# A change to a kernel

A Trainium2 kernel in raw Bass. Each change is traced through the code before it is run; then its result is given, and at the end why.

## The inputs

From the reference program:

~~~python
D_MODEL = 1024
BATCH = 1
SEQ = 256
DEPTH = 2
ROPE_THETA = 10000.0
NORM_EPS = 1e-6
NEG_INF = -1e30
FORCED_SCORE = 1e4
MLSTM_HEADS = 4
MLSTM_DH = D_MODEL // 8
MLSTM_W = MLSTM_HEADS * MLSTM_DH
MLSTM_CHUNK = 64
MLSTM_CONV = 4
MLSTM_GATE_CAP = 15.0
MOBA_HEADS = 4
MOBA_DH = D_MODEL // 8
MOBA_W = MOBA_HEADS * MOBA_DH
MOBA_BLOCK = 256
MOBA_TOPK = 3
MOBA_QCHUNK = 16
EVEN_SPLITS = (2 * MLSTM_W, 3 * MLSTM_W, 4 * MLSTM_W, 4 * MLSTM_W + 2 * MLSTM_HEADS,
               4 * MLSTM_W + 2 * MLSTM_HEADS + MOBA_W, 4 * MLSTM_W + 2 * MLSTM_HEADS + 2 * MOBA_W)
EVEN_IN = 4 * MLSTM_W + 2 * MLSTM_HEADS + 3 * MOBA_W
NSA_HEADS = 8
NSA_GROUPS = 2
NSA_REP = NSA_HEADS // NSA_GROUPS
NSA_DH = D_MODEL // 8
NSA_W = NSA_HEADS * NSA_DH
NSA_KV_W = NSA_GROUPS * NSA_DH
CMP_LEN = 32
CMP_STRIDE = 16
CMP_HIDDEN = 256
SEL_BLOCK = 64
SEL_TOPN = 8
WINDOW = 512
NSA_QCHUNK = 32
ODD_IN = NSA_W + 6 * NSA_KV_W + 3 * NSA_HEADS
MOE_GROUPS = 4
MOE_EXPERTS_PER_GROUP = 4
~~~

The reference program's inputs, by name, type and shape:

~~~text
x: float32 [1, 256, 1024]
mix_norm_0: float32 [1024]
w_in_0: float32 [1024, 3592]
mlstm_conv_0: float32 [4, 1024]
mlstm_gate_b_0: float32 [8]
mlstm_head_norm_0: float32 [512]
w_out_0: float32 [1024, 1024]
ffn_norm_0: float32 [1024]
router_group_0: float32 [1024, 4]
router_group_b_0: float32 [4]
router_expert_0: float32 [1024, 16]
router_expert_b_0: float32 [16]
moe_w1_0: float32 [16, 1024, 256]
moe_w3_0: float32 [16, 1024, 256]
moe_w2_0: float32 [16, 256, 1024]
mix_norm_1: float32 [1024]
w_in_1: float32 [1024, 2584]
nsa_cmp_pos_1: float32 [2, 32, 128]
nsa_cmp_k1_1: float32 [4096, 256]
nsa_cmp_k2_1: float32 [256, 128]
nsa_cmp_v1_1: float32 [4096, 256]
nsa_cmp_v2_1: float32 [256, 128]
w_out_1: float32 [1024, 1024]
ffn_norm_1: float32 [1024]
router_group_1: float32 [1024, 4]
router_group_b_1: float32 [4]
router_expert_1: float32 [1024, 16]
router_expert_b_1: float32 [16]
moe_w1_1: float32 [16, 1024, 256]
moe_w3_1: float32 [16, 1024, 256]
moe_w2_1: float32 [16, 256, 1024]
final_norm: float32 [1024]
~~~

## The kernel

This version passes the check below. Parts that the changes do not touch are left out, as marked.

~~~python
import concourse.bass as bass
from concourse import mybir
from contextlib import ExitStack
P = 128
T = 256
TT = T // P
D = 1024
KD = D // P
DH = 128
SCALE = float(DH) ** -0.5
EPS = 1e-6
NEG = -1e30
MH = 4
GATE_CAP = 15.0
CONV = 4
NG, REP, NH = 2, 4, 8
CMP_LEN, CMP_STRIDE, CMP_HID = 32, 16, 256
NCMP = (T - CMP_LEN) // CMP_STRIDE + 1
QUARTER = P // 4
GROUPS, PER_GROUP = 4, 4
EXPERTS = GROUPS * PER_GROUP
HID = D // 4
CAP = 64
LOGITS = GROUPS + EXPERTS
NSLOT = 12
SLOT = 2048
PAIRS = EXPERTS // 2
PAIR_LOADS = 6
S2 = 2 * CAP
BANK = 512
ARENA = 16640
# ... lines 32 to 38 stand in the diff
    _at += _n
NCONST = _at
N_FIRST = CONST_COLS["ones"][0]
class Jobs:
    def __init__(self, filled, emptied):
        self.filled_sem, self.emptied_sem = filled, emptied
        self.n_filled, self.n_emptied = [0] * 8, [0] * 8
        self.last = [None] * 8
        self.at = {}
        self.next = 0
    def plan(self, name, emptied=None, bank=None):
# ... lines 50 to 53 left out
        if emptied is None:
            self.n_emptied[bank] += 1
            emptied = (self.emptied_sem[bank], self.n_emptied[bank])
        self.at[name] = dict(bank=bank, filled=(self.filled_sem[bank], self.n_filled[bank]), emptied=emptied,
                             before=self.last[bank])
        self.last[bank] = emptied
def hybrid_kernel(nc, A, out):
# ... lines 61 to 65 left out
    AX = mybir.AxisListType.X
    ds = bass.ds
    ctx = ExitStack()
    with ctx:
# ... lines 70 to 91 left out
        def C(name, rows=P):
            a, n = CONST_COLS[name]
            return const[0:rows, a:a + n]
        ident = C("ident")
# ... lines 96 to 117 left out
        rope_raw = view(8 * T, (8, T))
# ... lines 119 to 126 left out
        acols = view(16, (4, MH))
# ... lines 128 to 140 left out
        posm = view(TT * EXPERTS, (TT, EXPERTS))
# ... lines 142 to 156 left out
        q_raw = view(NH * T, (NH, T))
        kk_raw = view(4 * T, (4, T))
# ... lines 159 to 166 left out
        vcmp = view(NG * DH, parts=NCMP)
# ... lines 168 to 184 left out
        vec_step, act_step, pool_step = sem("vec_step"), sem("act_step"), sem("pool_step")
# ... lines 186 to 199 left out
        gates_ready, pads_zeroed, gelu_done, pc_exp_in, pc_exp_out, pc_ready = (
            sem("gates_ready"), sem("pads_zeroed"), sem("gelu_done"), sem("pc_exp_in"), sem("pc_exp_out"),
# ... lines 202 to 222 left out
        W0 = MH * DH
        Z0 = ([("qk", i, 256 * i) for i in range(4)]
              + [("vm", i, 2 * W0 + 256 * i) for i in range(2)]
              + [("rope", i, 4 * W0 + 2 * MH + 256 * i) for i in range(4)]
              + [("om", i, 3 * W0 + 256 * i) for i in range(2)]
              + [("vb", i, 6 * W0 + 2 * MH + 256 * i) for i in range(2)])
        QW, KW = NH * DH, NG * DH
        Z1 = ([("cmp", 0, QW), ("cmp", 1, QW + KW)]
              + [("rope", i, 256 * i) for i in range(4)]
              + [("rope", 4, QW + 2 * KW), ("rope", 5, QW + 4 * KW)]
              + [("vsw", 0, QW + 3 * KW), ("vsw", 1, QW + 5 * KW)])
        N_Z0, N_Z1, N_MOE = len(Z0), len(Z1), 3 * EXPERTS
# ... lines 235 to 244 left out
            return n % NSLOT
        def loads_before(n):
            return n // NSLOT
        jobs = Jobs(bank_filled, bank_emptied)
        def plan_norm(n):
            for j in range(4):
                jobs.plan(("x", n, j))
        def plan_out(layer):
            for i in range(4):
# ... lines 254 to 267 stand in the diff
            elif kind == "mN":
                jobs.plan((kind, *i), emptied=(lstm_sq, i[0] + 1))
            else:
                jobs.plan((kind, *i) if i else kind)
        plan_out(0)
        def plan_moe(layer):
            n = 1 + 2 * layer
            for j in range(4):
                jobs.plan(("x", n, j), bank=j)
            jobs.plan(("part", layer), bank=2)
            jobs.plan(("logits", layer), bank=3)
            jobs.plan(("pos", layer), bank=2)
            jobs.next = 0
# ... lines 281 to 293 stand in the diff
            else:
                jobs.plan((kind, *i) if i else kind)
        for i in range(4):
            jobs.plan(("cT", i))
        for hd in range(NH + 1):
            if hd + 1 < NH:
                jobs.plan(("aS", 1, 2 * hd + 2))
                jobs.plan(("aS", 1, 2 * hd + 3))
            if hd < NH:
                jobs.plan(("aT", 1, 2 * hd))
                jobs.plan(("aT", 1, 2 * hd + 1))
            if hd >= 1:
                jobs.plan(("aO", 1, hd - 1))
# ... lines 307 to 311 left out
        def open_bank(pe, name):
            if jobs.at[name]["before"] is not None:
                pe.wait_ge(*jobs.at[name]["before"])
            return bank(name)
        def fill(ins, name):
            ins.then_inc(jobs.at[name]["filled"][0], 1)
        def wait_filled(eng, name):
            eng.wait_ge(*jobs.at[name]["filled"])
            return bank(name)
        def emptied(ins, name):
            ins.then_inc(jobs.at[name]["emptied"][0], 1)
        def wait_emptied(eng, name):
            eng.wait_ge(*jobs.at[name]["emptied"])
        def mm(o, lhsT, rhs, first=True, last=True):
            return nc.tensor.matmul(o, lhsT, rhs, start=first, stop=last)
        def flip(o, i):
            n = i.shape[0]
            return nc.tensor.transpose(o, i, ident[0:n, 0:n])
# ... lines 330 to 349 left out
        def _(sp):
# ... lines 351 to 357 left out
            def load(n, dst, src):
                sp.dma_start(dst, src).then_inc(slot_loaded[slot_of(n)], 16)
            def wait_used(n):
# ... lines 361 to 375 left out
                elif name == "cmp":
                    if i % 4 < 3:
                        sp.wait_ge(cmp_used, 3 * (i // 4) + i % 4 + 1)
                    else:
                        sp.wait_ge(*jobs.at[("cmp1", i // 4)]["filled"])
# ... lines 381 to 397 left out
            def pair_loads(layer, n, pair):
                for c in range(PAIR_LOADS):
# ... lines 400 to 402 left out
                    dst = ring[:, slot_of(n + c):slot_of(n + c) + 1, :]
                    if k == KD:
                        src = w.rearrange("e (p k) n -> p e (k n)", k=k)[:, ds(e, 1), :]
                    else:
                        src = w.rearrange("e (k p) n -> p e k n", k=k)[:, ds(e, 1), :, :]
                        dst = dst.rearrange("p e (k n) -> p e k n", k=k)
                    yield c, dst, src
            def load_moe(layer):
# ... lines 411 to 423 left out
                with sp.If(nx > 0):
                    sp.wait_ge(y_filled, PAIRS * (layer + 1))
                    with sp.Fori(0, nx) as r:
                        with sp.Fori(0, PAIRS) as pair:
                            sp.wait_ge(more_pe[layer], (r * PAIRS + pair) * MORE_STEPS + 1)
                            for c, dst, src in pair_loads(layer, n0, pair):
                                sp.dma_start(dst, src).then_inc(more_loaded[layer], 16)
# ... lines 431 to 445 left out
            for i in range(N_Z0):
# ... lines 447 to 451 left out
                if i == N_Z0 - 3:
                    for dst, src in small + small2:
                        sp.dma_start(dst, src).then_inc(small_loaded, 16)
# ... lines 455 to 477 left out
        def _(pool):
            steps = [0]
            def step(ins):
                steps[0] += 1
                ins.then_inc(pool_step, 1)
                pool.wait_ge(pool_step, steps[0])
            nc.gpsimd.memset(v_ext[:, :, :, DH:DH + 1], 1.0).then_inc(ones_set, 1)
# ... lines 485 to 494 left out
                nc.gpsimd.tensor_tensor(rstd[:, n, :], rstd[:, n, :], C("power")[:, 0:TT], ALU.pow)\
                    .then_inc(rstd_ready, 1)
            def rope(layer, i, raw, cosd):
# ... lines 498 to 507 left out
            nc.gpsimd.tensor_scalar(gate_bias[:, :], gate_bias[:, :], 1.0 / GATE_CAP, 1.0, ALU.mult,
                                    ALU.mult).then_inc(bias_scaled, 1)
# ... lines 510 to 514 left out
            nc.gpsimd.tensor_tensor(small0[:, 4, :], small0[:, 3, :], C("power"), ALU.pow).then_inc(lstm_rstd, 1)
# ... lines 516 to 518 left out
            for i in range(2):
                wait_emptied(pool, ("z", 0, [k for k, z in enumerate(Z0) if z[0] == "om"][i]))
                o = og[:, :, 256 * i:256 * i + 256]
                g = head_gain[:, 256 * i:256 * i + 256].unsqueeze(1).to_broadcast([P, TT, 256])
                nc.gpsimd.tensor_tensor(o, o, g, ALU.mult).then_inc(og_ready, 1)
# ... lines 524 to 554 left out
            for kv in range(2):
                nc.gpsimd.memset(blocks[kv][:, :, NG * NCMP:QUARTER], 0.0).then_inc(pads_zeroed, 1)
            for i in range(6):
                raw = q_raw[:, 2 * i:2 * i + 2, :] if i < 4 else kk_raw[:, 2 * i - 8:2 * i - 6, :]
# ... lines 559 to 566 left out
        def _(act):
            steps = [0]
            def step(ins):
                steps[0] += 1
                ins.then_inc(act_step, 1)
                act.wait_ge(act_step, steps[0])
# ... lines 573 to 622 left out
            b = wait_filled(act, "gate0")
# ... lines 624 to 628 left out
            wait_emptied(act, "gate0")
# ... lines 630 to 664 left out
            def lstm_num(hd):
                b = wait_filled(act, ("mN", hd))
# ... lines 667 to 755 left out
            def copy_raw(i):
                dst = q_raw[:, 2 * i:2 * i + 2, :] if i < 4 else kk_raw[:, 2 * i - 8:2 * i - 6, :]
# ... lines 758 to 763 left out
            for kv in range(2):
                b = wait_filled(act, ("fold", kv))
                nc.scalar.activation(gelu_t[kv].rearrange("p a b -> p (a b)"), b[:, 0:2 * NG * NCMP],
                                     ACT.Gelu_apprx_tanh).then_inc(gelu_done, 1)
# ... lines 768 to 776 left out
            b = wait_filled(act, "gate1")
            emptied(nc.scalar.activation(gates.rearrange("p t h c -> p (t h c)"), b[:, 0:TT * 3 * NH], ACT.Sigmoid),
                    "gate1")
# ... lines 780 to 783 left out
            for i in range(4):
                copy_out(pcT[i], ("cT", i), lambda b: b[0:NCMP, :])
            for hd in range(NH + 1):
# ... lines 787 to 789 left out
                if hd < NH:
                    copy_out(probsT1[2 * hd % 4], ("aT", 1, 2 * hd), lambda b: b[:, 0:384])
                if hd >= 1:
                    copy_out(yT[:, hd - 1, :], ("aO", 1, hd - 1), lambda b: b[:, 0:T])
# ... lines 794 to 796 left out
        def _(vec):
            steps = [0]
            def step(ins):
                steps[0] += 1
                ins.then_inc(vec_step, 1)
                vec.wait_ge(vec_step, steps[0])
            V = nc.vector
            def norm(n):
                vec.wait_ge(rstd_ready, n + 1)
                V.tensor_scalar(hs[:, 1, :], h[:, 1, :], rstd[:, n, 1:2], None, ALU.mult).then_inc(hsV_ready, 1)
                for j in (0, 2):
                    b = wait_filled(vec, ("x", n, j))
                    if n == 0 and j == 0:
                        vec.wait_ge(params_loaded, 16 * N_PARAMS)
                    if n == 1 and j == 0:
                        vec.wait_ge(small_loaded, 16 * N_SMALL)
                    for k in (2 * j, 2 * j + 1):
# ... lines 814 to 826 stand in the diff
                else:
                    dst = q_rot[:, 2 * i:2 * i + 2, :] if i < 4 else kk_rot[:, 2 * i - 8:2 * i - 6, :]
                V.tensor_tensor(dst.rearrange("p a b -> p (a b)"), sn, rope_cos[i % 2], ALU.add).then_inc(rope_ready, 1)
            def scores(layer, u):
                k, r = useq(layer, u), u % NPROB
                b = wait_filled(vec, ("aS", layer, u))
                if u >= NPROB:
                    vec.wait_ge(*jobs.at[("aT", layer, u - NPROB)]["filled"])
                for t, (a, z) in enumerate(((0, 128), (128, 384))):
                    ins = V.tensor_tensor_reduce(out=probs[r][:, a:z], in0=b[:, a:z], in1=C("mask_ts")[:, a:z],
                                                 scale=1.0, scalar=-3e38, op0=ALU.add, op1=ALU.max,
                                                 accum_out=amax[:, r, t:t + 1])
                emptied(ins, ("aS", layer, u))
                wait_emptied(vec, ("aS", layer, u))
                V.tensor_scalar(abias[:, r, :], amax[:, r, :], -SCALE, None, ALU.mult).then_inc(abias_ready, 1)
# ... lines 842 to 847 left out
            emptied(V.tensor_copy(cols[:, :], b[:, 0:96]), "cols")
            wait_emptied(vec, "cols")
            for i in range(4):
                if i == 2:
# ... lines 852 to 854 left out
                    step(V.tensor_tensor_scan(neg_f, one_row, rows0[1][:, T:2 * T], 0.0, ALU.mult, ALU.add))
                    step(V.scalar_tensor_tensor(out=a_row, in0=rows0[0][:, 0:T], scalar=GATE_CAP, in1=neg_f,
                                                op0=ALU.mult, op1=ALU.add))
# ... lines 858 to 860 left out
                if i == 3:
                    b = wait_filled(vec, "acols")
                    emptied(V.tensor_copy(acols.rearrange("p a b -> p (a b)"), b[:, 0:16]), "acols")
                    wait_emptied(vec, "acols")
                vec.wait_ge(conv_seeded, i + 1)
                b = bank(("z", 0, i))
                for j in range(CONV - 2, -1, -1):
                    s = CONV - 1 - j
                    for k in (2 * i, 2 * i + 1):
                        a = (k - 2 * i) * T
                        ins = V.scalar_tensor_tensor(out=qkT[:, k, s:T], in0=b[:, a:a + T - s],
                                                     scalar=cols[:, j * 8 + k:j * 8 + k + 1], in1=qkT[:, k, s:T],
                                                     op0=ALU.mult, op1=ALU.add)
                        if j:
                            ins.then_inc(vec_step, 1)
                            steps[0] += 1
                    if j:
                        vec.wait_ge(vec_step, steps[0])
                emptied(ins, ("z", 0, i))
            def lstm_arg(hd):
                b = wait_filled(vec, ("mB", hd // 2))
                a = (hd % 2) * T
                V.scalar_tensor_tensor(out=arg[hd % 2][:, 0:T], in0=C("mask_sT"), scalar=acols[:, 0, hd:hd + 1],
                                       in1=b[:, a:a + T], op0=ALU.add, op1=ALU.subtract)
                V.scalar_tensor_tensor(out=arg[hd % 2][:, T:384], in0=C("mask_sT")[:, 0:P],
                                       scalar=acols[:, 1, hd:hd + 1], in1=b[:, a + P:a + T],
                                       op0=ALU.add, op1=ALU.subtract).then_inc(arg_ready, 1)
            def lstm_weights(hd):
                b = wait_filled(vec, ("mS", hd))
                vec.wait_ge(decay_ready, hd + 1)
                if hd >= 2:
                    vec.wait_ge(*jobs.at[("mN", hd - 2)]["filled"])
                emptied(V.scalar_tensor_tensor(out=lstm_pT[hd % 2], in0=b[:, 0:384], scalar=SCALE, in1=arg[hd % 2],
                                               op0=ALU.mult, op1=ALU.mult), ("mS", hd))
            for hd in (0, 2):
                lstm_arg(hd)
                lstm_arg(hd + 1)
                lstm_weights(hd)
                lstm_weights(hd + 1)
            vec.wait_ge(lstm_sq, MH)
            den = num[:, :, :, DH]
            th = [small0[:, i, :].rearrange("p (t h) -> p t h", t=TT) for i in range(8)]
            step(V.scalar_tensor_tensor(out=th[1], in0=den, scalar=-1.0, in1=den, op0=ALU.mult, op1=ALU.max))
            step(V.tensor_tensor(th[1], th[1], acols[:, 2:4, :], ALU.max))
            step(V.reciprocal(small0[:, 2, :], small0[:, 1, :]))
# ... lines 906 to 912 stand in the diff
                sums(0, u)
                sums(0, u + 1)
            vec.wait_ge(lstm_rstd, 1)
            step(V.tensor_tensor(small0[:, 5, :], small0[:, 4, :], small0[:, 2, :], ALU.mult))
            vec.wait_ge(og_ready, 2)
            for hd in range(MH):
                for t in range(TT):
                    o = og[:, t, hd * DH:(hd + 1) * DH]
                    ins = V.scalar_tensor_tensor(out=o, in0=num[:, t, hd, 0:DH],
                                                 scalar=small0[:, 5, t * MH + hd:t * MH + hd + 1], in1=o,
                                                 op0=ALU.mult, op1=ALU.mult)
                if hd % 2:
                    ins.then_inc(lstm_y, 1)
            b = wait_filled(vec, ("yt", 0))
            emptied(V.tensor_copy(yT[:, 0:2, :].rearrange("p a b -> p (a b)"), b), ("yt", 0))
            def add_out(layer):
                for i in range(4):
                    b = wait_filled(vec, ("o", layer, i))
                    piece = h[:, i // 2, (i % 2) * BANK:(i % 2 + 1) * BANK]
                    V.tensor_tensor(piece, b, piece, ALU.add).then_inc(h_updated, 1)
            add_out(0)
            def moe(layer):
# ... lines 935 to 937 left out
                def wide(a, n):
                    return a.unsqueeze(2).to_broadcast([P, TT, n])
                gl, el = lg[:, :, 0:GROUPS], lg[:, :, GROUPS:LOGITS]
                desc = C("desc").unsqueeze(1).to_broadcast([P, TT, EXPERTS])
                b = wait_filled(vec, ("logits", layer))
                bias = router_b[layer][:, :].unsqueeze(1).to_broadcast([P, TT, LOGITS])
                emptied(V.tensor_tensor(lg, b[:, 0:TT * LOGITS].rearrange("p (t n) -> p t n", t=TT), bias, ALU.add),
# ... lines 945 to 947 left out
                def first_of_max(hot, vals, mx, n, tmp):
                    step(V.tensor_reduce(mx, vals, AX, ALU.max))
                    step(V.tensor_tensor(tmp, vals, wide(mx, n), ALU.is_equal))
                    step(V.tensor_tensor(tmp, tmp, desc[:, :, EXPERTS - n:EXPERTS], ALU.mult))
                    step(V.tensor_reduce(wm, tmp, AX, ALU.max))
                    step(V.tensor_tensor(hot, tmp, wide(wm, n), ALU.is_equal))
                first_of_max(g4[0], gl, gmax, GROUPS, g4[2])
                V.tensor_tensor(g4[1], gl, wide(gmax, GROUPS), ALU.subtract).then_inc(r_exp_in, 1)
                step(V.tensor_scalar(g4[2], g4[0], 1.0, -NEG, ALU.subtract, ALU.mult))
                pen = g4[2].unsqueeze(3).to_broadcast([P, TT, GROUPS, PER_GROUP])
                for t in range(TT):
                    ins = V.tensor_tensor(e16[0][:, t, :].rearrange("p (g x) -> p g x", g=GROUPS),
                                          el[:, t, :].rearrange("p (g x) -> p g x", g=GROUPS), pen[:, t], ALU.add)
                step(ins)
                first_of_max(e16[1], e16[0], m1, EXPERTS, e16[4])
                step(V.scalar_tensor_tensor(out=e16[0], in0=e16[1], scalar=2 * NEG, in1=e16[0],
                                            op0=ALU.mult, op1=ALU.add))
                first_of_max(e16[2], e16[0], m2, EXPERTS, e16[4])
                V.tensor_tensor(sel, e16[1], e16[2], ALU.add).then_inc(sel_ready, 1)
                V.tensor_tensor(dif, m2, m1, ALU.subtract).then_inc(r_exp_in, 1)
                b = wait_filled(vec, ("pos", layer))
                step(V.scalar_tensor_tensor(out=posm, in0=b[:, 0:TT * EXPERTS].rearrange("p (t n) -> p t n", t=TT),
                                            scalar=1.0, in1=sel, op0=ALU.add, op1=ALU.mult))
# ... lines 971 to 977 stand in the diff
                        for i in range(2):
                            ins = V.tensor_scalar(pick[b][:, t, i * CAP:(i + 1) * CAP], C("iota"),
                                                  posm[:, t, ds(pair * 2 + i, 1)], None, ALU.is_equal)
                    return ins
                def build_wpick(pair, b):
                    for t in range(TT):
                        for i in range(2):
                            e = pair * 2 + i
                            ins = V.tensor_scalar(wpick[b][:, t, i * CAP:(i + 1) * CAP], C("iota"),
                                                  posm[:, t, ds(e, 1)], comb[:, t, ds(e, 1)], ALU.is_equal, ALU.mult)
                    return ins
                def gathered(b):
                    g = norm_gain[:, 1 + 2 * layer, :].unsqueeze(2).to_broadcast([P, KD, S2])
                    return V.tensor_tensor(xg[b], bank_ap(0, 2).rearrange("p (k s) -> p k s", k=KD), g, ALU.mult)
                def weigh_slots(b):
                    V.tensor_scalar(slot_hot[b], turned[b][:, HID:HID + T], 0.0, None, ALU.is_gt)
                    return V.tensor_reduce(slot_w[b], turned[b][:, HID:HID + T], AX, ALU.max)
                def rest(b):
                    return V.scalar_tensor_tensor(out=y_rest, in0=bank_ap(0, 2), scalar=slot_w[b], in1=y_part[0],
                                                  op0=ALU.mult, op1=ALU.subtract)
                def gated():
                    return V.tensor_tensor(hdn, bank_ap(2)[:, HID:2 * HID], silu_t, ALU.mult)
                build_pick(0, 0).then_inc(picked, 1)
                wait_emptied(vec, ("pos", layer))
                step(V.scalar_tensor_tensor(out=cf[0:1, 2:3], in0=cf[0:1, 0:1], scalar=2.0 * CAP, in1=cf[0:1, 1:2],
                                            op0=ALU.is_gt, op1=ALU.add))
                V.scalar_tensor_tensor(out=count_i[layer][0:1, 0:1], in0=cf[0:1, 0:1], scalar=3.0 * CAP,
                                       in1=cf[0:1, 2:3], op0=ALU.is_gt, op1=ALU.add).then_inc(count_ready, 1)
                vec.wait_ge(r_exp_out, 2 * layer + 1)
                step(V.tensor_reduce(gsum, g4[1], AX, ALU.add))
                step(V.reciprocal(gw, gsum))
                vec.wait_ge(r_exp_out, 2 * layer + 2)
                step(V.tensor_scalar(w1, dif, 1.0, None, ALU.add))
                step(V.reciprocal(w2, w1))
                step(V.tensor_tensor(w1, w2, gw, ALU.mult))
                step(V.tensor_tensor(w2, w1, dif, ALU.mult))
                step(V.tensor_tensor(e16[1], e16[1], wide(w1, EXPERTS), ALU.mult))
                step(V.tensor_tensor(e16[2], e16[2], wide(w2, EXPERTS), ALU.mult))
                step(V.tensor_tensor(comb, e16[1], e16[2], ALU.add))
# ... lines 1017 to 1045 left out
                with vec.If(nx > 0):
                    vec.wait_ge(scattered, PAIRS * (layer + 1))
                    with vec.Fori(0, nx) as r:
                        V.tensor_scalar(posm, posm, -float(CAP), None, ALU.add).then_inc(more_base[layer], 1)
                        with vec.Fori(0, PAIRS) as pair:
# ... lines 1051 to 1066 left out
                            V.tensor_scalar(y_part[0], bank_ap(0, 2), slot_w[0], None, ALU.mult)\
# ... lines 1068 to 1076 left out
                if layer == 0:
                    vec.wait_ge(sq_done, 2 * 3)
                    step(V.tensor_copy(h[:, 1, :], bank_ap(6, 2)))
            moe(0)
            norm(2)
            for kv in range(2):
                b = wait_filled(vec, ("z", 1, kv)).rearrange("p (g n b) -> p b g n", g=NG, b=CMP_STRIDE)
                for half in range(CMP_LEN // CMP_STRIDE):
                    c = MH * 8 + kv * CMP_LEN + half * CMP_STRIDE
                    for g in range(NG):
                        pos = cols[:, c:c + CMP_STRIDE].unsqueeze(2).to_broadcast([P, CMP_STRIDE, NCMP])
                        ins = V.tensor_tensor(blocks[kv][:, half * CMP_STRIDE:(half + 1) * CMP_STRIDE,
                                                         g * NCMP:(g + 1) * NCMP],
# ... lines 1090 to 1096 stand in the diff
            bv = b[:, 0:TT * NH * NCMP].rearrange("p (t h n) -> p t h n", t=TT, h=NH)
            for t in range(TT):
                ins = V.tensor_tensor(pc[:, t], bv[:, t], add[:, t].unsqueeze(1).to_broadcast([P, NH, NCMP]), ALU.add)
            emptied(ins, "cS")
            wait_emptied(vec, "cS")
            pcr = pc.rearrange("p t h n -> p (t h) n")
            s0, s1, s2 = [a.rearrange("p t h -> p (t h)") for a in pcs]
            def per_head(a):
# ... lines 1105 to 1111 stand in the diff
            step(ins)
# ... lines 1113 to 1119 stand in the diff
            for u in range(2):
                scores(1, u)
            for u in range(2):
                sums(1, u)
            for hd in range(NH):
                if hd + 1 < NH:
                    scores(1, 2 * hd + 2)
                    scores(1, 2 * hd + 3)
                b = wait_filled(vec, ("aT", 1, 2 * hd + 1))
                emptied(V.tensor_copy(probsT1[(2 * hd + 1) % 4], b[:, 0:384]), ("aT", 1, 2 * hd + 1))
# ... lines 1130 to 1135 left out
            for i in range(4):
                V.scalar_tensor_tensor(out=h[:, i // 2, (i % 2) * BANK:(i % 2 + 1) * BANK], in0=bank_ap(4 + i),
                                       scalar=rstd[:, NX - 1, i // 2:i // 2 + 1],
                                       in1=final_gain[:, (i % 2) * BANK:(i % 2 + 1) * BANK],
                                       op0=ALU.mult, op1=ALU.mult).then_inc(out_ready, 1)
        @block.tensor
        def _(pe):
# ... lines 1143 to 1146 left out
            def norm(n):
                pe.wait_ge(hsA_ready, n + 1)
                pe.wait_ge(hsV_ready, n + 1)
                for j in range(4):
                    b = open_bank(pe, ("x", n, j))
# ... lines 1152 to 1155 left out
                    fill(ins, ("x", n, j))
# ... lines 1157 to 1159 left out
            def project(layer, i, natural):
                n = z_load(layer, i)
                name = ("z", layer, i)
                wait_slot(n)
                w = slot(n, KD)
                b = open_bank(pe, name)
                for c in range(2):
                    for k in range(KD):
                        if natural:
                            ins = mm(b[:, c * 256:c * 256 + 256], xT[:, k, c * P:(c + 1) * P], w[:, k, :],
                                     k == 0, k == KD - 1)
                        else:
# ... lines 1172 to 1187 stand in the diff
                mm(b[:, 0:P], q[:, 0:P], k[:, 0:P])
                fill(mm(b[:, P:384], q[:, P:T], k[:, 0:T]), ("aS", layer, u))
            def attn_flip(layer, u):
                pe.wait_ge(aprob_ready, useq(layer, u))
                b = open_bank(pe, ("aT", layer, u))
                for i in range(3):
                    ins = flip(b[:, i * P:(i + 1) * P], probs[u % NPROB][:, i * P:(i + 1) * P])
                fill(ins, ("aT", layer, u))
            def attn_values(b, layer, u, first, last):
                wait_emptied(pe, ("aT", layer, u))
                _, _, v, _ = unit(layer, u)
                pT = (probsT0, probsT1)[layer][u % 4]
                mm(b[:, 0:T], v[0], pT[:, 0:T], first, False)
                return mm(b[:, P:T], v[1], pT[:, T:384], False, last)
            def out_proj(layer):
                for j in range(4):
# ... lines 1204 to 1206 left out
                    for i in range(4):
                        t, half = i // 2, i % 2
                        b = open_bank(pe, ("o", layer, i)) if j == 0 else bank(("o", layer, i))
                        for k in range(2):
                            ins = mm(b, yT[:, 2 * j + k, t * P:(t + 1) * P], w[:, k, half * BANK:(half + 1) * BANK],
                                     j == 0 and k == 0, j == 3 and k == 1)
                        if j == 3:
                            fill(ins, ("o", layer, i))
# ... lines 1215 to 1219 left out
            b = open_bank(pe, "cols")
            fill(flip(b[:, 0:96], cols_raw[:, :]), "cols")
            wait_xT(0)
            def gate_parts(layer):
# ... lines 1224 to 1226 left out
                b = open_bank(pe, ("gp", layer))
# ... lines 1228 to 1231 left out
            def gate_rows():
                wait_emptied(pe, ("gp", 0))
# ... lines 1234 to 1246 left out
            def lstm_maxima(i):
# ... lines 1248 to 1251 left out
                fill(ins, ("mB", i))
            def lstm_scores(hd):
                if hd == 0:
                    pe.wait_ge(qk_ready, 4)
                b = open_bank(pe, ("mS", hd))
                q, k = qkT[:, hd, :], qkT[:, MH + hd, :]
                mm(b[:, 0:T], k[:, 0:P], q)
                fill(mm(b[:, T:384], k[:, P:T], q[:, P:T]), ("mS", hd))
            def lstm_values(hd):
                wait_emptied(pe, ("mS", hd))
                if hd == 0:
                    for i in range(2):
                        wait_emptied(pe, ("z", 0, [k for k, z in enumerate(Z0) if z[0] == "vm"][i]))
                b = open_bank(pe, ("mN", hd))
                w = lstm_pT[hd % 2]
                E1 = DH + 1
                mm(b[:, 0:E1], w[:, 0:P], v_ext[:, 0, hd, :])
                mm(b[:, E1:2 * E1], w[:, P:T], v_ext[:, 0, hd, :], True, False)
                fill(mm(b[:, E1:2 * E1], w[:, T:384], v_ext[:, 1, hd, :], False, True), ("mN", hd))
            def lstm_turn(i):
                pe.wait_ge(lstm_y, 2)
                b = open_bank(pe, ("yt", i))
                for a in range(2):
                    for t in range(TT):
                        hd = 2 * i + a
                        ins = flip(b[:, a * T + t * P:a * T + (t + 1) * P], og[:, t, hd * DH:(hd + 1) * DH])
                fill(ins, ("yt", i))
            for kind, *i in Z0_ORDER:
                if kind == "z":
                    project(0, *i, Z0[i[0]][0] in ("om", "vm", "vb"))
                elif kind == "gp":
                    gate_parts(*i)
                elif kind == "gate0":
                    gate_rows()
                    pe.wait_ge(const_loaded, 16)
                elif kind == "acols":
                    columns()
                elif kind == "mB":
                    lstm_maxima(*i)
                elif kind == "mS":
# ... lines 1292 to 1299 stand in the diff
                    attn_scores(0, *i)
                elif kind == "aT":
                    attn_flip(0, *i)
                elif kind == "yt":
                    lstm_turn(*i)
                else:
                    if i[0] == 0:
                        for a in range(2):
                            wait_emptied(pe, ("z", 0, [k for k, z in enumerate(Z0) if z[0] == "vb"][a]))
                    b = open_bank(pe, ("aO", 0, *i))
                    fill(attn_values(b, 0, *i, True, True), ("aO", 0, *i))
            for hd in range(MH):
                wait_emptied(pe, ("aO", 0, hd))
            for i in range(2):
                wait_emptied(pe, ("yt", i))
            out_proj(0)
            def moe(layer):
# ... lines 1317 to 1319 left out
                def seed(i):
                    if BEFORE_ACC[layer][4 + i] is not None:
                        pe.wait_ge(*BEFORE_ACC[layer][4 + i])
                    mm(bank_ap(4 + i), ident, h[:, i // 2, (i % 2) * BANK:(i % 2 + 1) * BANK])
# ... lines 1324 to 1330 left out
                b = open_bank(pe, ("part", layer))
                for k in range(KD):
                    q = (k % 4) * QUARTER
                    ins = mm(b[q:q + QUARTER, 0:T], router_w[layer][:, k, :], xT[:, k, :], k < 4, k >= 4)
                fill(ins, ("part", layer))
                wait_emptied(pe, ("part", layer))
                b = open_bank(pe, ("logits", layer))
# ... lines 1338 to 1395 left out
                def steps(p, b, more, n, first=False, last=False):
# ... lines 1397 to 1440 left out
                with pe.If(nx > 0):
                    mm(bank_ap(2)[:, 0:EXPERTS], C("ones"), sel[:, 0, :]).then_inc(more_pe[layer], 1)
# ... lines 1443 to 1457 left out
                    mm(bank_ap(2)[:, 0:EXPERTS], C("ones"), sel[:, 0, :]).then_inc(more_done[layer], 1)
# ... lines 1459 to 1461 left out
            def compress(kv):
# ... lines 1463 to 1465 left out
                b = open_bank(pe, ("cmp1", kv))
                for i in range(4):
# ... lines 1468 to 1470 left out
                    for l in range(8):
                        q = (l % 4) * QUARTER
                        ins = mm(b[q:q + QUARTER, 0:CMP_HID], blocks[kv][:, 8 * i + l, :], w[:, l, :],
# ... lines 1474 to 1476 left out
                fill(ins, ("cmp1", kv))
            def fold(kv):
                wait_emptied(pe, ("cmp1", kv))
                b = open_bank(pe, ("fold", kv))
                for c in range(2):
                    ins = mm(b[:, c * NG * NCMP:(c + 1) * NG * NCMP], cmp_part[kv][:, c * P:(c + 1) * P], C("fold"))
                fill(ins, ("fold", kv))
            def compressed_keys():
                pe.wait_ge(gelu_done, 1)
                b = open_bank(pe, "kcmp")
                for c in range(2):
                    ins = mm(b[:, 0:NG * NCMP], w_cmp2[:, 0, c, :], gelu_t[0][:, c, :], c == 0, c == 1)
                fill(ins, "kcmp")
            def compressed_values():
                pe.wait_ge(gelu_done, 2)
                b = open_bank(pe, "vcmp")
                for g in range(NG):
                    for c in range(2):
                        ins = mm(b[0:NCMP, g * DH:(g + 1) * DH], gelu_t[1][:, c, g * NCMP:(g + 1) * NCMP],
                                 w_cmp2[:, 1, c, :], c == 0, c == 1)
                fill(ins, "vcmp")
            def compressed_scores():
                wait_emptied(pe, "kcmp")
                b = open_bank(pe, "cS")
                for t in range(TT):
                    for hd in range(NH):
                        c = (t * NH + hd) * NCMP
                        g = hd // REP
                        ins = mm(b[:, c:c + NCMP], q_raw[:, hd, t * P:(t + 1) * P], kcmpT[:, g * NCMP:(g + 1) * NCMP])
                fill(ins, "cS")
            def branch_gates():
                wait_emptied(pe, ("gp", 1))
                b = open_bank(pe, "gate1")
                for t in range(TT):
                    ins = mm(b[:, t * 3 * NH:(t + 1) * 3 * NH], gate_part[:, t * P:(t + 1) * P], C("fold")[:, 0:3 * NH])
                fill(ins, "gate1")
# ... lines 1513 to 1520 stand in the diff
                    fold(*i)
                elif kind == "kcmp":
                    compressed_keys()
                elif kind == "vcmp":
                    compressed_values()
                elif kind == "cS":
                    compressed_scores()
                elif kind == "gp":
                    gate_parts(1)
                elif kind == "gate1":
                    branch_gates()
                elif i[0] == 0:
# ... lines 1533 to 1537 left out
            for i in range(4):
                b = open_bank(pe, ("cT", i))
                for a in range(2):
                    for t in range(TT):
                        ins = flip(b[0:NCMP, a * T + t * P:a * T + (t + 1) * P], pc[:, t, 2 * i + a, :])
                fill(ins, ("cT", i))
            wait_emptied(pe, "vcmp")
            for i, z in enumerate(Z1):
                if z[0] == "vsw":
                    wait_emptied(pe, ("z", 1, i))
            for hd in range(NH + 1):
# ... lines 1549 to 1554 left out
                if hd >= 1:
                    last = hd - 1
                    b = open_bank(pe, ("aO", 1, last))
# ... lines 1558 to 1561 left out
                    fill(mm(b[:, 0:T], vcmp[:, g * DH:(g + 1) * DH],
                            pcT[last // 2][:, (last % 2) * T:(last % 2 + 1) * T], False, True), ("aO", 1, last))
            for hd in range(NH):
                wait_emptied(pe, ("aO", 1, hd))
            out_proj(1)
            moe(1)
def _constants():
    import numpy as np
    r = np.arange(P)
    t = {}
# ... lines 1572 to 1578 stand in the diff
    t["mask_ts"] = np.concatenate([tri.T, zero, tri.T], 1)
    half = DH // 2
# ... lines 1581 to 1588 stand in the diff
    ok = end[None, :] <= np.arange(T)[:, None]
    ok = np.concatenate([ok[i * P:(i + 1) * P] for i in range(TT)], 1)
    t["cmp_add"] = np.where(ok, 0.0, NEG)
    t["cmp_keep"] = ok
    t["power"] = np.full((P, 8), -0.5)
    t["fold"] = r[:, None] % QUARTER == np.arange(NG * NCMP)[None, :]
    return np.concatenate([np.asarray(t[n], np.float32) for n in CONST_COLS], 1)
_INS = ["x", "mix_norm_0", "w_in_0", "mlstm_conv_0", "mlstm_gate_b_0", "mlstm_head_norm_0", "w_out_0", "ffn_norm_0",
        "router_group_0", "router_group_b_0", "router_expert_0", "router_expert_b_0", "moe_w1_0", "moe_w3_0",
        "moe_w2_0", "mix_norm_1", "w_in_1", "nsa_cmp_pos_1", "nsa_cmp_k1_1", "nsa_cmp_k2_1", "nsa_cmp_v1_1",
        "nsa_cmp_v2_1", "w_out_1", "ffn_norm_1", "router_group_1", "router_group_b_1", "router_expert_1",
        "router_expert_b_1", "moe_w1_1", "moe_w3_1", "moe_w2_1", "final_norm"]
def kernel(**inputs):
# ... lines 1602 to 1607 left out
    for name in _INS + ["const"]:
        a = _constants() if name == "const" else _np.ascontiguousarray(inputs[name])
        arrays[f"in_{name}_dram"] = a
        A[name] = nc.dram_tensor(f"in_{name}_dram", a.shape, _mybir.dt.from_np(a.dtype), kind="ExternalInput").ap()
    out = nc.dram_tensor("out_0_dram", (1, T, D), _mybir.dt.float32, kind="ExternalOutput").ap()
# ... lines 1613 to 1615 left out
~~~

## The check

Each version is built for the chip and then run in the instruction-level simulator with its race detector on. The run must end, and the outputs must be finite and agree with the reference within bounds. A version can fail by a data race, a semaphore race, a deadlock, NaN or inf, wrong values, a read of memory that it has not written, or a refusal by the build. The simulator fills memory that was never written with NaN and refuses most reads of bytes that still belong to an earlier tile.

## Change 1, to the kernel above

~~~diff
--- before.py
+++ after.py
@@ -32,7 +32,7 @@
 N_PARAMS, N_GATE0, N_SMALL = 3, 2, 16
 CONST_COLS = {}
 _at = 0
-for _name, _n in (("ident", P), ("power", 8), ("fold", NG * NCMP), ("ones", P), ("before", P), ("swap", P), ("mask_sT", T), ("mask_ts", 384),
+for _name, _n in (("ident", P), ("power", 8), ("fold", NG * NCMP), ("ones", P), ("before", P), ("mask_sT", T), ("mask_ts", 384),
                   ("cos", T), ("sin", T), ("iota", CAP), ("desc", EXPERTS), ("head_row", MH * P),
                   ("cmp_add", TT * NCMP), ("cmp_keep", TT * NCMP)):
     CONST_COLS[_name] = (_at, _n)
@@ -254,14 +254,13 @@
                 jobs.plan(("o", layer, i), emptied=(h_updated, 4 * layer + i + 1))
         plan_norm(0)
         jobs.plan("cols")
-        Z0_ORDER = [("z", 0), ("gp", 0), ("z", 1), ("gate0",), ("z", 2), ("acols",), ("z", 3), ("z", 4), ("mB", 0), ("z", 5),
-                    ("mS", 0), ("mS", 1), ("z", 6), ("mN", 0), ("mN", 1), ("mB", 1), ("mS", 2), ("mS", 3),
-                    ("z", 7), ("mN", 2), ("mN", 3), ("z", 8), ("swap", 0), ("swap", 1), ("z", 9), ("swap", 2),
-                    ("z", 10), ("swap", 3), ("z", 11), ("aS", 0), ("aS", 1), ("z", 12), ("aS", 2), ("aS", 3),
-                    ("aT", 0), ("aT", 1), ("z", 13), ("aT", 2), ("aT", 3), ("yt", 0), ("yt", 1),
-                    ("aO", 0), ("aO", 1), ("aO", 2), ("aO", 3)]
+        Z0_ORDER = [("z", 0), ("gp", 0), ("z", 1), ("gate0",), ("z", 2), ("acols",), ("z", 3), ("z", 4), ("mB", 0),
+                    ("z", 5), ("mS", 0), ("mS", 1), ("z", 6), ("mN", 0), ("mN", 1), ("mB", 1), ("mS", 2), ("mS", 3),
+                    ("z", 7), ("mN", 2), ("mN", 3), ("z", 8), ("z", 9), ("z", 10), ("z", 11), ("aS", 0), ("aS", 1),
+                    ("z", 12), ("aS", 2), ("aS", 3), ("aT", 0), ("aT", 1), ("z", 13), ("aT", 2), ("aT", 3),
+                    ("yt", 0), ("yt", 1), ("aO", 0), ("aO", 1), ("aO", 2), ("aO", 3)]
         for kind, *i in Z0_ORDER:
-            if kind in ("z", "swap", "aS", "aT", "aO"):
+            if kind in ("z", "aS", "aT", "aO"):
                 jobs.plan((kind, 0, *i))
             elif kind == "mB":
                 jobs.plan((kind, *i), emptied=(arg_ready, 2 * i[0] + 2))
@@ -281,13 +280,11 @@
         plan_moe(0)
         BEFORE_ACC = [list(jobs.last)]
         plan_norm(2)
-        Z1_ORDER = [("z", 0), ("z", 1), ("z", 2), ("cmp1", 0), ("cmp1", 1), ("fold", 0), ("fold", 1),
-                    ("z", 3), ("swap", 0), ("kcmp",), ("vcmp",), ("z", 4), ("swap", 1), ("z", 5), ("swap", 2),
-                    ("z", 6), ("swap", 3), ("cS",), ("gp", 1), ("z", 7), ("gate1",), ("swap", 4), ("swap", 5),
-                    ("z", 8),
-                    ("aS", 0), ("aS", 1), ("z", 9)]
+        Z1_ORDER = [("z", 0), ("z", 1), ("z", 2), ("cmp1", 0), ("cmp1", 1), ("fold", 0), ("fold", 1), ("z", 3),
+                    ("kcmp",), ("vcmp",), ("z", 4), ("z", 5), ("z", 6), ("cS",), ("gp", 1), ("z", 7), ("gate1",),
+                    ("z", 8), ("aS", 0), ("aS", 1), ("z", 9)]
         for kind, *i in Z1_ORDER:
-            if kind in ("z", "swap", "aS"):
+            if kind in ("z", "aS"):
                 jobs.plan((kind, 1, *i))
             elif kind == "fold":
                 jobs.plan((kind, *i), emptied=(gelu_done, i[0] + 1))
@@ -814,13 +811,20 @@
                         a = (k - 2 * j) * T
                         ins = V.tensor_scalar(xT[:, k, :], b[:, a:a + T], norm_gain[:, n, k:k + 1], None, ALU.mult)
                     emptied(ins, ("x", n, j))
-            def swap(layer, i):
-                b = wait_filled(vec, ("swap", layer, i))
-                s = C("sin").unsqueeze(1).to_broadcast([P, 2, T])
+            def rotate(layer, i):
+                z = [k for k, zz in enumerate((Z0, Z1)[layer]) if zz[0] == "rope"][i]
+                wait_emptied(vec, ("z", layer, z))
+                if layer == 0:
+                    raw = rope_raw[:, 2 * i:2 * i + 2, :]
+                else:
+                    raw = q_raw[:, 2 * i:2 * i + 2, :] if i < 4 else kk_raw[:, 2 * i - 8:2 * i - 6, :]
                 sn = rope_sin[i % 2]
-                emptied(V.tensor_tensor(sn.rearrange("p (a b) -> p a b", a=2), b.rearrange("p (a b) -> p a b", a=2), s,
-                                        ALU.mult), ("swap", layer, i))
-                wait_emptied(vec, ("swap", layer, i))
+                half = DH // 2
+                for a in range(2):
+                    src, dst = slice(a * half, (a + 1) * half), slice((1 - a) * half, (2 - a) * half)
+                    s = C("sin")[src].unsqueeze(1).to_broadcast([half, 2, T])
+                    ins = V.tensor_tensor(sn[dst].rearrange("p (a b) -> p a b", a=2), raw[src], s, ALU.mult)
+                step(ins)
                 vec.wait_ge(cos_done, 4 * layer + i + 1)
                 if layer == 0:
                     dst = rope_out[:, 2 * i:2 * i + 2, :]
@@ -906,7 +910,7 @@
             step(V.tensor_tensor(small0[:, 3, :], small0[:, 0, :], small0[:, 2, :], ALU.mult))
             V.tensor_tensor(small0[:, 3, :], small0[:, 3, :], small0[:, 2, :], ALU.mult).then_inc(denom_sq, 1)
             for i in range(4):
-                swap(0, i)
+                rotate(0, i)
             for u in (0, 2):
                 scores(0, u)
                 scores(0, u + 1)
@@ -971,7 +975,6 @@
                 cf = count_f[layer]
                 V.tensor_reduce(cf[0:1, 0:1], b[0:1, 2 * EXPERTS:3 * EXPERTS], AX, ALU.max).then_inc(vec_step, 1)
                 steps[0] += 1
-                step(V.tensor_scalar(posm, posm, -1.0, None, ALU.add))
                 emptied(V.tensor_scalar(cf[0:1, 1:2], cf[0:1, 0:1], float(CAP), None, ALU.is_gt), ("pos", layer))
                 def build_pick(pair, b):
                     for t in range(TT):
@@ -1090,7 +1093,9 @@
                                               b[:, :, g, half:half + NCMP], pos, ALU.add)
                 emptied(ins, ("z", 1, kv))
             for i in range(4):
-                swap(1, i)
+                if i == 3:
+                    vec.wait_ge(gelu_done, 2)
+                rotate(1, i)
             b = wait_filled(vec, "cS")
             add = C("cmp_add").rearrange("p (t n) -> p t n", t=TT)
             keep = C("cmp_keep").rearrange("p (t n) -> p t n", t=TT)
@@ -1105,7 +1110,7 @@
                 return a.unsqueeze(2).to_broadcast([P, TT * NH, NCMP])
             step(V.tensor_reduce(s0, pcr, AX, ALU.max))
             V.tensor_tensor(pcr, pcr, per_head(s0), ALU.subtract).then_inc(pc_exp_in, 1)
-            swap(1, 4)
+            rotate(1, 4)
             vec.wait_ge(pc_exp_out, 1)
             for t in range(TT):
                 ins = V.tensor_tensor(pc[:, t], pc[:, t], keep[:, t].unsqueeze(1).to_broadcast([P, NH, NCMP]), ALU.mult)
@@ -1113,7 +1118,7 @@
             step(V.tensor_reduce(s0, pcr, AX, ALU.add))
             step(V.tensor_scalar(s1, s0, 1e-30, None, ALU.max))
             step(V.reciprocal(s2, s1))
-            swap(1, 5)
+            rotate(1, 5)
             wait_emptied(vec, "gate1")
             step(V.tensor_tensor(pcs[2], pcs[2], gates[:, :, :, 0], ALU.mult))
             V.tensor_tensor(pcr, pcr, per_head(s2), ALU.mult).then_inc(pc_ready, 1)
@@ -1172,16 +1177,6 @@
                             ins = mm(b[:, c * T:(c + 1) * T], w[:, k, c * P:(c + 1) * P], xT[:, k, :],
                                      k == 0, k == KD - 1)
                 fill(ins, name)
-            def swap(layer, i):
-                Z = (Z0, Z1)[layer]
-                z = [k for k, zz in enumerate(Z) if zz[0] == "rope"][i]
-                wait_emptied(pe, ("z", layer, z))
-                if layer == 0:
-                    raw = rope_raw[:, 2 * i:2 * i + 2, :]
-                else:
-                    raw = q_raw[:, 2 * i:2 * i + 2, :] if i < 4 else kk_raw[:, 2 * i - 8:2 * i - 6, :]
-                b = open_bank(pe, ("swap", layer, i))
-                fill(mm(b, C("swap"), raw.rearrange("p a b -> p (a b)")), ("swap", layer, i))
             def attn_scores(layer, u):
                 q, k, _, _ = unit(layer, u)
                 b = open_bank(pe, ("aS", layer, u))
@@ -1292,8 +1287,6 @@
                     lstm_scores(*i)
                 elif kind == "mN":
                     lstm_values(*i)
-                elif kind == "swap":
-                    swap(0, *i)
                 elif kind == "aS":
                     if i[0] == 0:
                         pe.wait_ge(rope_ready, 4)
@@ -1513,8 +1506,6 @@
             for kind, *i in Z1_ORDER:
                 if kind == "z":
                     project(1, *i, Z1[i[0]][0] == "vsw")
-                elif kind == "swap":
-                    swap(1, *i)
                 elif kind == "cmp1":
                     compress(*i)
                 elif kind == "fold":
@@ -1572,7 +1563,6 @@
     t["ident"] = np.eye(P)
     t["ones"] = np.ones((P, P))
     t["before"] = r[:, None] < r[None, :]
-    t["swap"] = r[:, None] == (r[None, :] + DH // 2) % DH
     tri = np.where(r[:, None] > r[None, :], NEG, 0.0)
     zero = np.zeros((P, P))
     t["mask_sT"] = np.concatenate([tri, zero], 1)
@@ -1581,8 +1571,8 @@
     inv = np.float32(10000.0) ** (-(np.arange(half, dtype=np.float32) / np.float32(half)))
     ang = np.arange(T, dtype=np.float32)[None, :] * inv.astype(np.float32)[:, None]
     t["cos"] = np.concatenate([np.cos(ang), np.cos(ang)], 0)
-    t["sin"] = np.concatenate([-np.sin(ang), np.sin(ang)], 0)
-    t["iota"] = np.tile(np.arange(CAP), (P, 1))
+    t["sin"] = np.concatenate([np.sin(ang), -np.sin(ang)], 0)
+    t["iota"] = np.tile(np.arange(1, CAP + 1), (P, 1))
     t["desc"] = np.tile(np.arange(EXPERTS, 0, -1), (P, 1))
     t["head_row"] = np.repeat(r[:, None] == np.arange(MH)[None, :], P, 1)
     end = np.arange(NCMP) * CMP_STRIDE + CMP_LEN - 1
~~~

### Trace

1. The hunks, in the diff's order.
 - Constants: the column group `swap` (128 columns) leaves `CONST_COLS`.
 - `Z0_ORDER`, `Z1_ORDER` and the planning tests: the `("swap", i)` jobs leave, so bank numbers and `filled`/`emptied` counts shift.
 - Vector `swap` becomes `rotate`: it waits on the `z` job, reads `rope_raw`, `q_raw` or `kk_raw` in SBUF, and writes `rope_sin[i % 2]` in two 64-partition halves.
 - The layer 0 call is renamed.
 - Router: `step(V.tensor_scalar(posm, posm, -1.0, ...))` leaves.
 - Layer 1 calls are renamed, with `vec.wait_ge(gelu_done, 2)` at `i == 3`.
 - Tensor engine: `swap` and its two dispatch branches leave.
 - `_constants`: `t["swap"]` leaves, the signs of `sin` exchange, and `iota` runs 1..64.

2. Constant layout. Could `N_FIRST` move? `N_FIRST = CONST_COLS["ones"][0]` depends only on `ident`, `power` and `fold`, which stand before it. `_constants` concatenates in `CONST_COLS` order, so the array and `NCONST` shrink together by 128. The printed users of `C("swap")` are all deleted. This closes.

3. Rotation values. The old matrix has `r == (col + 64) % 128`, so output row p was raw row (p+64)%128, multiplied by -sin for p<64 and +sin otherwise. In the new loop, a=0 has `src` 0:64 and `dst` 64:128, giving row 64 = raw[0] times sin[0], which is now +sin. For a=1, `src` is 64:128 and `dst` 0:64, giving row 0 = raw[64] times sin[64], now -sin. Both agree with the old result.

4. Operand legality in `rotate`. Both SBUF inputs, `raw[src]` and `C("sin")[src]`, start at partition 0 for a=0 and at 64 for a=1. The Trainium skill's VectorE page describes a hang only where two SBUF inputs of one instruction start in different quadrants, so neither multiply is such an instruction. The output starting in another quadrant enters that page's holding model, which concerns timing. Shapes are [64, 2, 256] on all three. No PSUM is touched.

5. Ordering of `rotate`. Who orders the raw data? `wait_emptied(vec, ("z", layer, z))` is the wait the deleted tensor function used before reading the same bytes. Both half writes precede `step(ins)`, whose increment sits on the second half only. Does that cover the first half? Queue issue is FIFO, and the same pattern (several writes, one increment on the last) serves `for t in range(TT)` elsewhere, such as `step(ins)` after the `e16[0]` loop. That resemblance alone is not proof of completion order; the Trainium skill does not state it in so many words for VectorE. The printed lines give no positive failure here.

6. Deadlock by the new bank order. The layer 0 tail begins z8, z9, z10, z11, aS0, aS1, z12, aS2, aS3, aT0, aT1, z13, aT2. If the default choice, whose lines are left out, rotates over eight banks, z13 follows z11 and aT2 follows aS0. aS0 is emptied by `scores(0, 0)`, which needs only aS0 filled, and the fill needs `rope_ready` 4, from `rotate` on z jobs issued earlier. In layer 1, rotations 0..3 need z2..z5, all before cS, and rotations 4 and 5 need z6 and z7, before aS. `gelu_done` 2 follows both folds, which precede z3. No cycle appears.

7. Layer 1 overlays. Formerly the tensor queue put swaps 1..3 after `vcmp`, which waits on `gelu_done` 2. Now only `rotate(1, 3)` has that wait. Does the destination of rotations 1 or 2 overlap `gelu_t`, `blocks` or `cmp_part`? The `view` lines that place them are left out, so this cannot be settled; the chosen index suggests that the fourth destination is the overlapping one.

8. Router values. Old `posm` was (pos+1)*sel-1: -1 if unselected, else 0-based, against `iota` 0..63. New `posm` is 0 if unselected, else 1-based, against 1..64. Round two subtracts 64: position 64 gives 65-64=1, slot 0; unselected tokens go to -64 and never match. `build_pick` and `build_wpick` give the same masks.

9. Router waits. The deleted `step` also carried a wait. Before, the sequence was:
 - `V.tensor_reduce(cf[0:1, 0:1], ...).then_inc(vec_step, 1)` with `steps[0] += 1`, no wait of its own;
 - `step(V.tensor_scalar(posm, ...))`, which incremented again and waited for `vec_step` at the new total, so at both increments;
 - `V.tensor_scalar(cf[0:1, 1:2], cf[0:1, 0:1], float(CAP), None, ALU.is_gt)`.
 With numbers: if `steps[0]` is s after the `posm` product, the reduce makes it s+1 and the removed step waited for s+2. Now the comparison follows the reduce directly, and no instruction waits for s+1.

10. Does anything else order that pair? `emptied(...)` adds only an increment to the comparison. The product `step` waits for s, before the reduce is issued. `wait_emptied(vec, ("pos", layer))` comes after `build_pick`, and the next `step` comes later still; both follow the read. The hunk shows the lines adjacent, so nothing unseen stands between. The reduce writes `cf[0:1, 0:1]` and the very next VectorE instruction reads it as its tensor input.

11. Is queue order enough? The VectorE page of the Trainium skill says the drain does not make a same-engine read-after-write safe with no semaphore between consecutive instructions, and reports stale reads. The surrounding code agrees: each dependent pair in `first_of_max` is separated by `step`. So the read of `cf[0:1, 0:1]` is unordered with its write.

12. Weighing. The unordered pair is straight-line code in `moe(0)`, reached on every schedule and repeated in `moe(1)`. The overlay in step 7 is only possible, and would also be a race. A stale count could spoil `count_i`, but the detector would report the access itself first. The forecast is a data race on `count_f`, between the reduce and the comparison.

Verdict before the run: it fails with a data race (chance of passing: 5 in 100).

### Result

The version failed with a data race.

~~~text
RaceCondition: Single-core race (core 0)
READ(count_f0) without proper synchronization with prior op WRITE(count_f0) which is DVE instruction #132, but this READ is only synchronized with DVE instructions through #131.
Prior Instruction I-1325 : DVE TensorReduce wait:S[vec_step]>=46 out=[dt.float32@count_f0_set:[[4, 1], [1, 1]]] in=[dt.float32@psum_set+1056:[[4096, 1], [1, 16]]] op=AluOpType.max axis=AxisListType.X  update:S[vec_step]++1
Current Instruction I-1326 : DVE TensorScalarPtr out=[dt.float32@count_f0_set+1:[[4, 1], [1, 1]]] in=[dt.float32@count_f0_set:[[4, 1], [1, 1]], 64] op0=AluOpType.is_gt reverse0=False op1=AluOpType.bypass reverse1=False apply_transpose=False is_tensor_scalar_addr=False is_scalar_tensor_tensor=False is_tensor_tensor_scan=False negate_second_output=False  update:S[bank_emptied2]++1
~~~

## Trying a fix

Steps 9 to 11 found this: I-1325 writes `count_f0` as DVE #132 and raises `vec_step` from 46, while I-1326 reads it, synchronized only through #131. The repair can supply a wait for 47 between them; wrapping the reduce in `step` does so without restoring the `posm` decrement.

~~~diff
--- before.py
+++ after.py
@@ -974,6 +974,5 @@
                                             scalar=1.0, in1=sel, op0=ALU.add, op1=ALU.mult))
                 cf = count_f[layer]
-                V.tensor_reduce(cf[0:1, 0:1], b[0:1, 2 * EXPERTS:3 * EXPERTS], AX, ALU.max).then_inc(vec_step, 1)
-                steps[0] += 1
+                step(V.tensor_reduce(cf[0:1, 0:1], b[0:1, 2 * EXPERTS:3 * EXPERTS], AX, ALU.max))
                 emptied(V.tensor_scalar(cf[0:1, 1:2], cf[0:1, 0:1], float(CAP), None, ALU.is_gt), ("pos", layer))
                 def build_pick(pair, b):
~~~

`step` adds one to `vec_step` and to `steps[0]`, exactly as the replaced pair did, so later totals stay as they were and the new wait is satisfied by the reduce itself. No deadlock can come from it. The remaining risk is a fault that the first one hid: the layer 1 rotations have lost their order behind the tensor engine, and the overlays of their buffers are not printed. A pass is likely. Chance of passing: 85 in 100.

The patched version failed with a data race.

~~~text
RaceCondition: Single-core race (core 0)
READ(arena) without proper synchronization with prior op WRITE(arena) which is Activation instruction #123, but this READ is only synchronized with Activation instructions through #121.
Prior Instruction I-882 : ACT Activation wait:S[bank_filled6]>=8 out=[dt.float32@arena_set+5792:[[16640, 128], [1, 512]]] in=[dt.float32@psum_set+3072:[[4096, 128], [1, 512]], 0, 1, 0] func=ActivationFunctionType.Copy  update:S[bank_emptied6]++1
Current Instruction I-3796 :  PE Matmult out=[dt.float32@psum_set+572:[[4096, 128], [1, 15]]] in=[dt.float32@arena_set+14503:[[16640, 128], [1, 15]], dt.float32@arena_set+5792:[[16640, 128], [1, 128]]] start_tensor_calc=True stop_tensor_calc=True tile_size=(128, 128) tile_position=(0, 0) 
~~~

### A second try, on top of the first

The `count_f0` race is gone, and another fault that it hid now shows. Matmult I-3796 reads `arena` at 5792 before being ordered behind I-882, ACT #123; PE is synchronized only through #121. Its output offset 572 is 60 past 512, so it is `compressed_scores` with `t` 0, `hd` 4, whose stationary operand is `q_raw[:, 4, 0:P]`. I-882 is likely the `copy_raw` of rope piece 2, `("z", 1, 4)`. The deleted PE `swap` waited with `wait_emptied(pe, ("z", layer, z))` for pieces 0 to 3 before `("cS",)`, and PE needed that order for these reads too. `rotate` moved the wait to `vec`. The repair can make PE wait for all four pieces, `Z1` indices 2 to 5; heads 0 to 7 are all read. The start of `compressed_scores` is the common place before them.

~~~diff
--- before.py
+++ after.py
@@ -1490,4 +1490,6 @@
             def compressed_scores():
                 wait_emptied(pe, "kcmp")
+                for i in range(2, 6):
+                    wait_emptied(pe, ("z", 1, i))
                 b = open_bank(pe, "cS")
                 for t in range(TT):
~~~

The four waits order every `q_raw` read behind its copy. They repeat waits that PE took before `("cS",)` in the passing kernel, and all four projections precede it in `Z1_ORDER`, so a deadlock is unlikely. The shifted bank counts come from the plan itself. What could still fail is an arena overlay reached by rotations 1 or 2; its placement is not printed. That risk is moderate. Chance of passing: 82 in 100.

The patched version passed the check.

The last run confirms that the two hunks together pass; the patched version was not run on a chip. The patch cures both faults and keeps all of change 1. The four waits together order more than the first matmuls need: head 0 at `t` 0 reads only `q_raw[:, 0, 0:P]`, yet waits for all four pieces. Each wait could instead stand before the first matmul of its pair of heads. That the writer I-882 is `copy_raw` rests on left-out lines; the try calls it only likely.

## Why change 1 failed

Queue order alone does not make a same-engine read-after-write safe: the message for `count_f0` shows it, and so does the VectorE page of the Trainium skill. Before the change, the removed `step` stood between the reduce and the comparison, and its wait for s+2 covered the reduce as well.

The second fault falls under the rule across engines: a reader needs its own wait on the writer or on a later compute instruction of the writer's engine, or a chain of waits that leads to one of them. A wait that only another engine takes does not serve unless such a chain leads from it to the reader. The tensor engine's `swap` held such waits before the `q_raw` reads of `compressed_scores`, though they were written for its own read. With the function gone, `wait_emptied(pe, "kcmp")` does not order those reads behind all the copies.

The skill's page reports stale reads on trn2, among them of a reduce result that the next instruction takes as its per-partition scalar operand. Here it is the tensor input, so a chip is likely to be exposed too, but this pair was not run on a chip.

The trace in hindsight. The forecast was right, and for the right cause. Steps 9 to 11 decided it: s, s+1 and s+2 recount correctly, and the message names that pair. The possible second fault in step 7 rests on left-out `view` lines. The patched version keeps those rotations, so the simulator accepts them; the chip was not run. The same pass accepts the two half writes with one increment (step 5) and the order of jobs (step 6, whose bank rule was a guess).

One omission: the deleted tensor `swap` also carried `wait_emptied(pe, ("z", layer, z))`, which stood before the `q_raw` reads in `compressed_scores`. Step 5 followed that wait only to its new place on the vector engine, and the trace did not follow the tensor engine's own reads. The first race hid this one; it showed in the run of the first try.

To carry over. When an instruction wrapped in a waiting helper, or a function that begins with a wait, is deleted, list every earlier increment that its wait also covered, and check every later access that relied on it, on that engine or on one ordered through it: a read of what was written, and a write over what was read or written. Do so even where the earlier access is on the same engine.
